# A change to a kernel

A Trainium2 kernel in raw Bass for eight cores. Each change is traced through the code before it is run; then its result is given, and at the end why.

## The inputs

From the reference program:

~~~python
D_MODEL = 1024
BATCH = 1
SEQ = 2048
DEPTH = 1
MIX_WIDTH = D_MODEL
ATTN_WIDTH = MIX_WIDTH // 2
POOL_WIDTH = MIX_WIDTH - ATTN_WIDTH
DIFF_HEADS = 4
DIFF_HEAD_DIM = ATTN_WIDTH // (2 * DIFF_HEADS)
DIFF_V_DIM = 2 * DIFF_HEAD_DIM
POOL_WINDOWS = (2, 4, 8, 16)
POOL_GROUPS = len(POOL_WINDOWS)
POOL_GROUP_DIM = POOL_WIDTH // POOL_GROUPS
MEM_LEN = 256
CROSS_HEADS = 4
CROSS_HEAD_DIM = D_MODEL // CROSS_HEADS
D_FF = 4 * D_MODEL
ROPE_THETA = 10000.0
EPS = 1e-6
Q_BLOCK = 128
NEG_INF = -1e30
IN_COLS = 3 * ATTN_WIDTH + POOL_WIDTH
kernel_name = 'hymba_diffattn_pool_crossmem_layer'
_drawn_inputs = setup_inputs
def setup_inputs(seed: int = 0) -> dict:
    key = jax.random.key(seed)
    ks = jax.random.split(key, 24)
    L, D = DEPTH, D_MODEL
    return {
        'x': jax.random.normal(ks[0], (BATCH, SEQ, D), jnp.float32),
        'mem': jax.random.normal(ks[1], (BATCH, MEM_LEN, D), jnp.float32),
        'norm_mix_pre': _gain(ks[2], (L, D)),
        'w_in': _nrm(ks[3], (L, D, IN_COLS), D),
        'lambda_q1': 0.1 * jax.random.normal(ks[4], (L, DIFF_HEAD_DIM), jnp.float32),
        'lambda_k1': 0.1 * jax.random.normal(ks[5], (L, DIFF_HEAD_DIM), jnp.float32),
        'lambda_q2': 0.1 * jax.random.normal(ks[6], (L, DIFF_HEAD_DIM), jnp.float32),
        'lambda_k2': 0.1 * jax.random.normal(ks[7], (L, DIFF_HEAD_DIM), jnp.float32),
        'subln_gain': _gain(ks[8], (L, DIFF_V_DIM)),
        'pool_w': _nrm(ks[9], (L, POOL_GROUPS, POOL_GROUP_DIM, POOL_GROUP_DIM), POOL_GROUP_DIM),
        'pool_scale': 1.0 + 0.1 * jax.random.normal(ks[10], (L, POOL_WIDTH), jnp.float32),
        'w_out': _nrm(ks[11], (L, MIX_WIDTH, D), MIX_WIDTH),
        'norm_mix_post': _gain(ks[12], (L, D)),
        'norm_cross_pre': _gain(ks[13], (L, D)),
        'norm_mem': _gain(ks[14], (L, D)),
        'w_cq': _nrm(ks[15], (L, D, D), D),
        'w_ckv': _nrm(ks[16], (L, D, 2 * D), D),
        'w_co': _nrm(ks[17], (L, D, D), D),
        'norm_cross_post': _gain(ks[18], (L, D)),
        'norm_mlp_pre': _gain(ks[19], (L, D)),
        'w_up': _nrm(ks[20], (L, D, D_FF), D),
        'w_down': _nrm(ks[21], (L, D_FF, D), D_FF),
        'norm_mlp_post': _gain(ks[22], (L, D)),
    }
def setup_inputs(seed=0):
    import zlib
    import numpy as np
    out = dict(_drawn_inputs(seed))
    spreads = {}
    factors = {'lambda_k1': 3.617,
     'lambda_q2': 3.838,
     'subln_gain': 5.472,
     'norm_mix_post': 3.946,
     'norm_cross_pre': 4.543,
     'norm_mem': 3.268,
     'norm_cross_post': 47.537,
     'norm_mlp_pre': 56.551,
     'norm_mlp_post': 85.33}
    for name, (base, spread) in spreads.items():
        noise = np.random.default_rng([zlib.crc32(name.encode()), seed]).standard_normal(out[name].shape)
        drawn = base * np.exp(spread * noise) if base else spread * noise
        out[name] = __import__('jax').numpy.asarray(drawn.astype(out[name].dtype))
    for name, factor in factors.items():
        out[name] = (out[name] * factor).astype(out[name].dtype)
    return out
~~~

## The kernel

This version passes the check below. Parts that the changes do not touch are left out, as marked.

~~~python
from contextlib import ExitStack
import math
import numpy as np
import concourse.bass as bass
from concourse import mybir
F32 = mybir.dt.float32
F32R = mybir.dt.float32r
ALU = mybir.AluOpType
ACT = mybir.ActivationFunctionType
AX = mybir.AxisListType
CORES = 8
P = 128
D = 1024
S = 2048
KD = D // P
TILES = S // P
X_HALVES = (slice(0, KD // 2), slice(KD // 2, KD))
HEADS = 4
HD = 64
# ... lines 20 to 27 left out
CH = 4
CHD = D // CH
MEM = 256
MT = MEM // P
# ... lines 32 to 34 left out
BANK = 512
TOK = 2 * P
UNIT = 2048
W_K, W_V, W_Q, W_U = range(4)
Q_AFTER, U_AFTER = 2, 3
ROTATIONS = [("k", t) for t in range(Q_AFTER + 1)] + [("q", 0), ("q", 1)] + [("k", t) for t in range(Q_AFTER + 1, TILES)]
ROTATION = {what: n for n, what in enumerate(ROTATIONS)}
MIX_ORDER = (2, 3, 0, 1)
FFU = FF // 256
STEPS = ([("ck", h) for h in range(CH)] + [("mix", n) for n in MIX_ORDER] + [("cv", 0), ("cv", 1)]
         + [("cq", h) for h in range(CH)] + [("cv", 2), ("cv", 3)] + [("co", n) for n in range(KD // 2)] + [("up", 0)]
         + [s for i in range(1, FFU) for s in (("up", i), ("down", i - 1))] + [("down", FFU - 1)])
# ... lines 47 to 53 stand in the diff
    return sum(raw_slot(i) == raw_slot(j) for i in range(j + 1))
# ... lines 55 to 75 stand in the diff
def chunk_before(at):
    return max((n for n in range(at) if CHUNK_BANK[n] == CHUNK_BANK[at]), default=None)
def combines_after(h, r, n):
    return h + 1 if r == 0 else HEADS + 2 * h + n // 2 + 1
# ... lines 80 to 92 left out
SQUARES = (KEY_ROWS[:Q_AFTER + 1] + [("own", n) for n in range(3)] + KEY_ROWS[Q_AFTER + 1:]
           + [(norm, r) for norm in ("mix_z", "mix_x", "co_z", "co_x", "mlp_z") for r in range(2)])
STAT = {what: n for n, what in enumerate(SQUARES)}
STATS = len(SQUARES)
NORM_STAT = STAT["mix_z", 0]
def product(pe, out, w_hi, w_lo, x_hi, x_lo, start, stop):
    pe.matmul(out, w_hi, x_lo, start=start, stop=False)
    pe.matmul(out, w_hi, x_hi, start=False, stop=False)
    return pe.matmul(out, w_lo, x_hi, start=False, stop=stop)
# ... lines 102 to 109 left out
def f32(ap):
    return ap.bitcast(F32)
def build(nc, a, out):
    with ExitStack() as stack:
        def sb(name, shape, dtype=F32):
# ... lines 115 to 118 left out
        first = (nc.sbuf_base + 31) // 32 * 32
        KEYS, VALUES, WORK, SIDE = (first + 4 * sum(sizes[:n]) for n in range(4))
        sb("regions", [P, sum(sizes)])
        def place(name, region, at, *shape, dtype=F32):
            return shaped(nc.alloc_sbuf_tensor_at(name, [P, int(np.prod(shape))], dtype, offset=region + 4 * at)[:, :], shape)
        def w_place(part, what, k):
            at = {"hi": 0, "lo": BANK}[part]
# ... lines 126 to 128 left out
        w_hi, w_lo = ([[w_place(part, what, k) for k in range(KD)] for what in range(4)] for part in ("hi", "lo"))
# ... lines 130 to 134 left out
        own_rows = place("own_rows", SIDE, 7680, 3, D)
        kst = place("kst", KEYS, 0, COMPS, TILES, P, dtype=F32R)
# ... lines 137 to 144 stand in the diff
        q1 = [place(f"q1_{r}", SIDE, 7680 + 2048 * r, 2, HEADS, P, dtype=F32R) for r in range(2)]
        q2 = [place(f"q2_{r}", SIDE, 8704 + 2048 * r, 2, HEADS, P, dtype=F32R) for r in range(2)]
# ... lines 147 to 158 left out
        d_hi = in_keys("d_hi", 4, 0, GROUPS, TOK, dtype=F32R)
        d_lo = in_keys("d_lo", 5, 0, GROUPS, TOK, dtype=F32R)
# ... lines 161 to 183 stand in the diff
        ckT_hi = place("ckT_hi", KEYS, 0, KD, MEM, dtype=F32R)
        ckT_lo = place("ckT_lo", KEYS, 2048, KD, MEM, dtype=F32R)
        cv_hi = place("cv_hi", KEYS, 4096, MT, D, dtype=F32R)
        cv_lo = place("cv_lo", KEYS, 6144, MT, D, dtype=F32R)
        at = sb("attention_small", [P, 256])
# ... lines 189 to 217 left out
        cos = [tables[:, HD * b:HD * (b + 1)] for b in range(2)]
        sin = [tables[:, HD * (2 + b):HD * (3 + b)] for b in range(2)]
        ident = sb("ident", [P, P])
        ones = sb("ones", [P, P])
        sub_gain = sb("sub_gain", [P, VD])
        gain_mix_pre = sb("gain_mix_pre", [P, KD])
        gain_mem = sb("gain_mem", [P, KD])
# ... lines 225 to 233 left out
        rstd = sb("rstd", [P, STATS])
# ... lines 235 to 239 left out
        ps = stack.enter_context(nc.psum_tensor("banks", [P, 8, BANK], F32))
# ... lines 241 to 249 left out
        ms_done, eps_done, rstd_done = sem("ms_done"), sem("eps_done"), sem("rstd_done")
        q_mm, u_mm, k_mm, v_mm = sem("q_mm"), sem("u_mm"), sem("k_mm"), sem("v_mm")
        diag_done, spread_mm, spread_copied = sem("diag_done"), sem("spread_mm"), sem("spread_copied")
        rope_step, rope_done = sem("rope_step"), sem("rope_done")
        qT_mm, q_hi_done, q_lo_done = sem("qT_mm"), sem("q_hi_done"), sem("q_lo_done")
        kT_mm, k_hi_done, k_lo_done = sem("kT_mm"), sem("k_hi_done"), sem("k_lo_done")
        x_raw_in, x_raw_1_in, x_row_in = sem("x_raw_in"), sem("x_raw_1_in"), sem("x_row_in")
        tables_in = [sem(f"tables_in{b}") for b in range(2)]
        x_hi_done, x_lo_done, v_copied = sem("x_hi_done"), sem("x_lo_done"), sem("v_copied")
# ... lines 259 to 262 left out
        mask_in, memT_in = sem("mask_in"), sem("memT_in")
        m_normed, mT_hi_done, mT_lo_done = sem("m_normed"), sem("mT_hi_done"), sem("mT_lo_done")
        scores_mm, chunk_maxed, shift_done, exp_done = (sem("scores_mm"), sem("chunk_maxed"), sem("shift_done"),
                                                        sem("exp_done"))
        factor_step, combined = sem("factor_step"), sem("combined")
        aT_mm, aT_copied, value_mm = sem("aT_mm"), sem("aT_copied"), sem("value_mm")
        o_copied, o_sq_done, o_mean_step, o_rstd_done, o_normed = (
            sem("o_copied"), sem("o_sq_done"), sem("o_mean_step"), sem("o_rstd_done"), sem("o_normed"))
        oT_mm, oT_hi_done, oT_lo_done = sem("oT_mm"), sem("oT_hi_done"), sem("oT_lo_done")
        raw_in = [sem(f"raw_in{s}") for s in range(RAWS + 1)]
        ring_hi_done, ring_lo_done, step_mm, half_mm = (sem("ring_hi_done"), sem("ring_lo_done"), sem("step_mm"),
                                                        sem("half_mm"))
        ck_hi_done, ck_lo_done = sem("ck_hi_done"), sem("ck_lo_done")
# ... lines 276 to 292 left out
        U_BANK = (3, 4, 5, 6)
# ... lines 294 to 300 stand in the diff
        TALL_BANK = {"ck": (2, 2, 2, 2), "cv": (6, 7, 4, 5), "cq": (4, 5, 6, 7), "up": (0, 1, 6, 7)}
# ... lines 302 to 316 left out
        def raw_rows(t):
            return x_raw_1 if t == 1 else x_raw
# ... lines 319 to 321 left out
        with nc.Block() as block:
            @block.sync
            def _(sp):
# ... lines 325 to 388 left out
                sp.wait_ge(x_lo_done, 2 * TILES)
# ... lines 390 to 403 stand in the diff
                for j in range(5):
                    unit_load(j)
                sp.wait_ge(scores_mm, TOTAL_CHUNKS)
# ... lines 407 to 426 left out
            def _(pool):
# ... lines 428 to 430 left out
                def inverse_rms(n, rows=P):
# ... lines 432 to 436 left out
                    pool.tensor_tensor(rstd[:rows, col], mean_eps[:rows, col], minus_half[:rows, 0:1], ALU.pow
                                       ).then_inc(rstd_done, 1)
                for n in range(NORM_STAT):
                    inverse_rms(n, 2 * HALO if n == STAT["own", 2] else P)
# ... lines 441 to 452 stand in the diff
                    pool.wait_ge(o_mean_step, 2 + 2 * h + 2)
# ... lines 454 to 478 left out
            def _(act):
# ... lines 480 to 491 left out
                def own_split(n):
                    ks = slice(2 * n, 2 * n + 2)
# ... lines 494 to 498 left out
                def row_square(what):
                    act.wait_ge(x_row_in, 16 * (KEY_ROWS.index(what) + 1))
                    square(STAT[what], x_row, x_row)
                def x_split(t):
                    if t == 1:
# ... lines 504 to 513 stand in the diff
                    for c in range(2):
# ... lines 515 to 519 left out
                def k_high(t):
                    act.wait_ge(kT_mm, t + 1)
                    for c in range(2):
                        part = slice(c * HD, (c + 1) * HD)
                        done = act.activation(kst[part, c:COMPS:2, t], by_block(ps[part, 2]), ACT.Copy)
                    done.then_inc(k_hi_done, 1)
                def value_copy(step):
                    n = VS[step]
                    act.wait_ge(aT_mm, n + 1)
                    if n >= 2:
                        act.wait_ge(value_mm, n - 1)
                    act.activation(aT(step), by_block(ps[:, AT_BANK]), ACT.Copy).then_inc(aT_copied, 1)
                def exps(row):
                    h, r, c = row
                    i = ROW[row]
                    act.wait_ge(shift_done, i + 1)
                    if c == 0 and h >= 2:
# ... lines 537 to 546 stand in the diff
                        bank = CHUNK_BANK[first_chunk(i) + n]
# ... lines 548 to 553 stand in the diff
                    act.activation(o_junk, o_n[:, r, h * VD:(h + 1) * VD], ACT.Square, accum_out=o_sq[:, r, h:h + 1]
                                   ).then_inc(o_sq_done, 1)
                def gap(t, what):
                    row, moved, _ = gap_after(t, what)
                    if moved:
                        value_copy(moved)
                    if row:
                        exps(row)
                def o_copy(h):
                    act.wait_ge(value_mm, VS[h, 1, 3] + 1)
                    act.activation(o_n[:, 1, h * VD:(h + 1) * VD], ps[:, O_BANK, :VD], ACT.Copy).then_inc(o_copied, 1)
                    act.wait_ge(o_copied, h + 2)
                    o_squares(1, h)
                def tall_high(kind, n, dst, done, scale=1.0):
                    act.wait_ge(step_mm, AT[kind, n] + 1)
# ... lines 569 to 582 stand in the diff
                act.wait_ge(const_done, 1)
                act.activation(minus_half[:], ones[:, :HEADS], ACT.Copy, scale=-0.5).then_inc(const_done, 1)
# ... lines 585 to 587 left out
                x_split(1)
# ... lines 589 to 607 stand in the diff
                        act.activation(own_rstd_b, ps[:, SPREAD_BANK, :OWN], ACT.Copy).then_inc(spread_copied, 1)
# ... lines 609 to 626 left out
                    if t == 6:
                        act.wait_ge(pooled_step, 3)
                        act.activation(d_hi, pooled.rearrange("p g r n -> p g (r n)"), ACT.Copy).then_inc(d_hi_done, 1)
                    if t == 7:
                        act.wait_ge(y_mm, 1)
                        for g in range(GROUPS):
                            done = act.activation(y_hi[:, g], ps[:, 6 + g // 2, g % 2 * TOK:(g % 2 + 1) * TOK],
# ... lines 634 to 656 stand in the diff
                    if late_keys(t - 1):
# ... lines 658 to 688 stand in the diff
                        o_copy(HEADS - 1)
# ... lines 690 to 783 left out
            def _(dve):
# ... lines 785 to 789 left out
                def own_low(n):
                    ks = slice(2 * n, 2 * n + 2)
                    dve.wait_ge(own_hi_done, n + 1)
                    dve.tensor_tensor(own_lo[:, ks], own_raw[:, ks], f32(own_hi[:, ks]), ALU.subtract
                                      ).then_inc(own_lo_done, 1)
# ... lines 795 to 801 stand in the diff
                    scale, half = rstd[:, stat:stat + 1], HD // 2
                    dve.wait_ge(rstd_done, stat + 1)
# ... lines 804 to 819 left out
                def q_low(r):
                    dve.wait_ge(q_hi_done, r + 1)
                    dve.wait_ge(q2_zeroed, 2)
                    for c in range(2):
                        part = slice(c * HD, (c + 1) * HD)
                        done = dve.scalar_tensor_tensor(q2[r][part, c], by_block(ps[part, Q_BANK[r]]), HD ** -0.5,
                                                        f32(q1[r][part, c]), ALU.mult, ALU.subtract)
                    done.then_inc(q_lo_done, 1)
                def k_low(t):
                    dve.wait_ge(k_hi_done, t + 1)
                    for c in range(2):
                        part, other = slice(c * HD, (c + 1) * HD), slice((1 - c) * HD, (2 - c) * HD)
                        done = dve.tensor_tensor(kst[other, c:COMPS:2, t], by_block(ps[part, 2]),
                                                 f32(kst[part, c:COMPS:2, t]), ALU.subtract)
                    done.then_inc(k_lo_done, 1)
# ... lines 835 to 864 left out
                def diagonal(target, stat, rows=P):
                    dve.wait_ge(rstd_done, stat + 1)
                    dve.tensor_scalar(target, ident[:rows, :rows], rstd[:rows, stat:stat + 1], None, ALU.mult
                                      ).then_inc(diag_done, 1)
# ... lines 869 to 887 left out
                def combine(h, r):
                    at = 3 * (HEADS * r + h)
# ... lines 890 to 894 left out
                    dve.wait_ge(factor_step, at + 2)
                    dve.tensor_scalar(factor[:, r, h:h + 1], inverse[:, r, h:h + 1], sums[:, r, h, 0:1], minus_lam[:],
                                      ALU.mult, ALU.mult).then_inc(factor_step, 1)
                    dve.wait_ge(factor_step, at + 3)
                    for n in range(0, CHUNKS[r], 2):
# ... lines 900 to 905 stand in the diff
                        row_max(row)
                    if what == W_K and t > FIRST_GAP and not late_keys(t - 1):
                        k_low(t - 1)
                    if row and row[2] == 1:
                        combine(row[0], 0)
                def normed(n):
                    return (0, slice(0, HEADS), 0) if n == 1 else (1, slice(n - 2, n - 1), n - 1)
                def o_mean_square(r, heads, at):
                    l0 = sums[:, r, heads, 0]
                    dve.scalar_tensor_tensor(o_eps[:, r, heads], l0, EPS, l0, ALU.mult, ALU.mult).then_inc(o_mean_step, 1)
                    dve.wait_ge(o_mean_step, 2 * at + 1)
                    dve.wait_ge(o_sq_done, HEADS * r + heads.stop)
                    dve.scalar_tensor_tensor(o_mean[:, r, heads], o_sq[:, r, heads], 1.0 / VD, o_eps[:, r, heads],
                                             ALU.mult, ALU.add).then_inc(o_mean_step, 1)
                def o_gain(r, heads, at):
                    dve.wait_ge(o_rstd_done, at + 1)
                    for h in range(heads.start, heads.stop):
                        mine = o_n[:, r, h * VD:(h + 1) * VD]
                        done = dve.scalar_tensor_tensor(mine, mine, o_rstd[:, r, h:h + 1], sub_gain[:], ALU.mult, ALU.mult)
                    done.then_inc(o_normed, 1)
                dve.wait_ge(gain_in, 16)
                x_low(0)
                w_low(W_K, range(KD // 2))
# ... lines 929 to 935 stand in the diff
                        w_low(W_U)
                        dve.wait_ge(small_in, 16 * 7)
                        dve.wait_ge(q_mm, KD)
                        for r in range(2):
                            rotate(ROTATION["q", r], Q_BANK[r], STAT["own", r], own_cos[:, r], own_sin[:, r])
# ... lines 941 to 956 stand in the diff
                        for n in range(4):
# ... lines 958 to 977 left out
                    if t == 7:
                        dve.wait_ge(y_hi_done, 1)
                        for g in range(GROUPS):
                            done = dve.scalar_tensor_tensor(
# ... lines 982 to 986 left out
                    gap(t, W_K)
# ... lines 988 to 1007 stand in the diff
                                      ).then_inc(ring_lo_done, 1)
                def tall_low(kind, n, dst, hi, hi_done, done, scale=1.0):
                    dve.wait_ge(hi_done, n + 1)
                    dve.scalar_tensor_tensor(dst, tall_bank(kind, n).rearrange("p (d s) -> p d s", d=2), scale, f32(hi),
# ... lines 1012 to 1032 stand in the diff
                    o_gain(*normed(n))
                    low(n + 1)
# ... lines 1035 to 1040 left out
                def add_normed(r, nth, kind, norm, gain, z, scale=1.0, between=None):
                    stat = STAT[norm, r]
# ... lines 1043 to 1146 left out
            def _(pe):
                def project(t, what, bank, done, ks=range(KD)):
                    for k in ks:
                        if what == W_K and k % (KD // 2) == 0:
# ... lines 1151 to 1163 stand in the diff
                        pe.wait_ge(w_lo_done, KD * W_Q + k + 1)
                        for r in range(2):
# ... lines 1166 to 1191 left out
                def k_transpose(t):
                    pe.wait_ge(rope_done, ROTATION["k", t] + 1)
                    if t:
                        pe.wait_ge(k_lo_done, t)
                    else:
                        pe.wait_ge(small_in, 16 * 7)
                    transpose_rotated(2, rotated[ROTATION["k", t] % 2]).then_inc(kT_mm, 1)
                def scores(row, ns=None):
                    h, r, c = row
                    i = ROW[row]
                    for n in ns or range(CHUNKS[r]):
                        at = first_chunk(i) + n
                        bank, before = CHUNK_BANK[at], chunk_before(at)
                        if before is not None:
# ... lines 1206 to 1211 stand in the diff
                def transpose(step):
                    h, r, n = step
                    s = VS[step]
                    pe.wait_ge(combined, combines_after(h, r, n))
# ... lines 1216 to 1230 left out
                def gap(t, what):
                    row, moved, used = gap_after(t, what)
                    if used:
                        values(used)
                    if row:
                        scores(row)
                    if moved:
                        transpose(moved)
                pe.wait_ge(const_done, 1)
                for _ in range(WARM_UP):
                    pe.matmul(ps[:, SPREAD_BANK, :P], ones[:], ones[:], start=True, stop=True)
# ... lines 1242 to 1248 stand in the diff
                        for r in range(2):
                            n = ROTATION["q", r]
                            pe.wait_ge(rope_done, n + 1)
# ... lines 1252 to 1277 stand in the diff
                        k_transpose(0)
# ... lines 1279 to 1289 left out
                    if t == FIRST_GAP:
                        pe.wait_ge(k_lo_done, FIRST_GAP)
# ... lines 1292 to 1297 stand in the diff
                def tall(kind, n, x_hi, x_lo, amid={}):
                    hi, lo = unit(AT[kind, n], KD)
                    for i in range(2):
                        cols = slice(i * P, (i + 1) * P)
                        for k in range(KD):
                            if (i, k) in amid:
                                amid[i, k]()
                            last = product(pe, tall_bank(kind, n)[:, i * TOK:(i + 1) * TOK], hi[:, k, cols], lo[:, k, cols],
                                           x_hi[:, k], x_lo[:, k], start=(k == 0), stop=(k == KD - 1))
                    last.then_inc(step_mm, 1)
# ... lines 1308 to 1328 left out
                def transpose_rows(norm, r, count_unit=False):
                    for _, bank, ks in xt_groups(norm, r):
                        pe.wait_ge(x_new, 4 * norm + 2 * r + ks[-1] // 4 + 1)
                        for i, k in enumerate(ks):
                            last = pe.transpose(ps[:, bank, i * P:(i + 1) * P], x_own[:, r, k * P:(k + 1) * P], ident[:])
                            if count_unit and k == 0:
                                last.then_inc(step_mm, 1)
                        last.then_inc(xT_mm, 1)
                def differences(h, ns):
                    for n in ns:
                        step = (h, 1, n)
# ... lines 1340 to 1363 stand in the diff
                wide("mix", MIX_ORDER[0], y_hi, y_lo, MIX_ORDER[0] % 2 * 2, True)
                pe.wait_ge(o_normed, HEADS + 1)
                pe.wait_ge(ck_lo_done, CH)
# ... lines 1367 to 1496 left out
    cos, sin = rope_tables()
# ... lines 1498 to 1534 left out
~~~

## The check

Each version is built for the chip and then run in the instruction-level simulator with its race detector on. The run must end, and the outputs must be finite and agree with the reference within bounds. A version can fail by a data race, a semaphore race, a deadlock, NaN or inf, wrong values, a read of memory that it has not written, or a refusal by the build. The simulator fills memory that was never written with NaN and refuses most reads of bytes that still belong to an earlier tile.

## Change 1, to the kernel above

~~~diff
--- before.py
+++ after.py
@@ -47,7 +47,8 @@
 AT = {step: s for s, step in enumerate(STEPS)}
 RING = 4
 RAWS = 3
-EARLY_RAWS = (3, 0, 1, 0, 1)
+EARLY_RAWS = (2, 3, 2, 3, 2, 3)
+KEY_SLOT = RING + 1
 def raw_slot(j):
     return EARLY_RAWS[j] if j < len(EARLY_RAWS) else j % RAWS
 def raw_uses(j):
@@ -55,21 +56,23 @@
 def ring_slot(j):
     if j >= AT["up", 0]:
         return (j - AT["up", 0] - 1) % (RING + 1)
-    return 2 + j % 2 if j < CH else j % RING
+    if j < CH:
+        return 3 if j % 2 else KEY_SLOT
+    return j % RING
 ROWS = [(h, r, c) for r in range(2) for h in range(HEADS) for c in range(2)]
 ROW = {row: i for i, row in enumerate(ROWS)}
 CHUNKS = (2, 4)
 A_CHUNKS = 2 * HEADS * CHUNKS[0]
 TOTAL_CHUNKS = A_CHUNKS + 2 * HEADS * CHUNKS[1]
 AT_BANK, O_BANK = 6, 7
-A_BANKS, FIRST_BANKS, B_BANKS = (3, 4, 5), (3, 4, 5, 0, AT_BANK, O_BANK, 1, 3), (4, 5, 0, 1, 3)
+A_BANKS, FIRST_BANKS, B_BANKS = (3, 4, 5), (5, 0, 3, 4, AT_BANK, 2, 5, 0), (4, 1, 3, 5, 0)
 CHUNK_BANK = ([A_BANKS[n % len(A_BANKS)] for n in range(A_CHUNKS)] + list(FIRST_BANKS)
               + [B_BANKS[n % len(B_BANKS)] for n in range(TOTAL_CHUNKS - A_CHUNKS - len(FIRST_BANKS))])
 VALUE_STEPS = [(h, r, n) for r in range(2) for h in range(HEADS) for n in range(CHUNKS[r])]
 VS = {step: n for n, step in enumerate(VALUE_STEPS)}
 A_STEPS = VS[0, 1, 0]
 WARM_UP = 14
-LAST_VALUES = 5
+TAIL = TILES - 3
 FIRST_GAP = 8
 def first_chunk(i):
     return sum(CHUNKS[r] for _, r, _ in ROWS[:i])
@@ -137,8 +140,9 @@
         v_all = place("v_all", VALUES, 0, TILES, AW)
         x_raw = place("x_raw", SIDE, 0, KD, P)
         x_raw_1 = place("x_raw_1", VALUES, 0, KD, P)
-        x_hi = [place(f"x_hi{b}", SIDE, 2048 + 2048 * b, KD, P, dtype=F32R) for b in range(2)]
-        x_lo = [place(f"x_lo{b}", SIDE, 3072 + 2048 * b, KD, P, dtype=F32R) for b in range(2)]
+        x_at = (2048, 4096, 7680)
+        x_hi = [place(f"x_hi{b}", SIDE, at, KD, P, dtype=F32R) for b, at in enumerate(x_at)]
+        x_lo = [place(f"x_lo{b}", SIDE, at + 1024, KD, P, dtype=F32R) for b, at in enumerate(x_at)]
         x_row = place("x_row", SIDE, 1024, D)
         rotated = [place(f"rotated{b}", SIDE, 6144 + BANK * b, COMPS, HD) for b in range(2)]
         rope_b = place("rope_b", SIDE, 7168, COMPS, HD)
@@ -161,23 +165,23 @@
         pw_raw = in_keys("pw_raw", 6, 0, GROUPS, P)
         pw_hi = in_keys("pw_hi", 6, BANK, GROUPS, P, dtype=F32R)
         pw_lo = in_keys("pw_lo", 7, 0, GROUPS, P, dtype=F32R)
-        mem_diag = place("mem_diag", SIDE, 7680, 2, P)
-        mem_rstd_b = place("mem_rstd_b", SIDE, 7936, MEM)
+        mem_diag = place("mem_diag", WORK, 6144, 2, P)
+        mem_rstd_b = place("mem_rstd_b", WORK, 6400, MEM)
         o_n = place("o_n", SIDE, 8192, 2, AW)
         o_junk = place("o_junk", SIDE, 9216, VD)
         keys_tail = place("keys_tail", KEYS, 0, COMPS, S)[:, :, S - BANK:]
         e0_a = [keys_tail[:, 2 * b:2 * b + 2] for b in range(2)]
         e1_a = keys_tail[:, 4:6]
         aT_a = [by_block(keys_tail[:, 6 + s]) for s in range(2)]
-        e0_b = [place(f"e0_b{b}", SIDE, 4096 * (1 - b), 4, BANK) for b in range(2)]
-        e1_b = place("e1_b", SIDE, 2048, 4, BANK)
+        e0_b = [place(f"e0_b{b}", region, 0, 4, BANK) for b, region in enumerate((WORK, SIDE))]
+        e1_b = place("e1_b", WORK, 2048, 4, BANK)
         aT_b = [place(f"aT_b{s}", SIDE, 6144 + BANK * s, 4, P) for s in range(2)]
         mem_raw = place("mem_raw", SIDE, 0, KD, MEM)
         mT_hi = place("mT_hi", WORK, 4096, KD, MEM, dtype=F32R)
         mT_lo = place("mT_lo", WORK, 6144, KD, MEM, dtype=F32R)
         raws = [place(f"raws{s}", *at, UNIT) for s, at in
                 enumerate(((WORK, 8192), (WORK, 10240), (SIDE, 4096), (SIDE, 2048)))]
-        ring_place = ((KEYS, 8192), (KEYS, 12288), (WORK, 0), (WORK, 12288), (WORK, 4096))
+        ring_place = ((KEYS, 8192), (KEYS, 12288), (WORK, 0), (WORK, 12288), (WORK, 4096), (WORK, 8192))
         ring_hi = [place(f"ring_hi{s}", region, at, UNIT, dtype=F32R) for s, (region, at) in enumerate(ring_place)]
         ring_lo = [place(f"ring_lo{s}", region, at + UNIT, UNIT, dtype=F32R)
                    for s, (region, at) in enumerate(ring_place)]
@@ -294,7 +298,9 @@
         Q_BANK = (6, 7)
         SPREAD_BANK = 7
         def k_bank(t):
-            return 5 if t == 1 else 0
+            return {1: 5, TILES - 2: 3, TILES - 1: 4}.get(t, 0)
+        def x_buffer(t):
+            return 2 if t == TILES - 1 else t % 2
         def v_bank(t):
             return 4 if t == 1 else 1
         WIDE_BANK = {"mix": (0, 4), "co": (6, 0), "down": (2, 4)}
@@ -390,14 +396,12 @@
                 sp.wait_ge(ms_done, NORM_STAT)
                 sp.dma_start(mem_raw, a["memT"]).then_inc(memT_in, 16)
                 def unit_load(j):
-                    if j == 0:
-                        sp.wait_ge(v_mm, TILES - 1)
-                    elif j <= 2:
-                        sp.wait_ge(v_mm, TILES)
-                    elif j <= 4:
+                    if j <= 1:
+                        sp.wait_ge(v_mm, TILES - 2 + j)
+                    elif j <= 5:
                         sp.wait_ge(ring_lo_done, j - 1)
-                    elif j == 5:
-                        sp.wait_ge(aT_mm, VS[2, 1, 3] + 1)
+                    elif j <= 7:
+                        sp.wait_ge(step_mm, CH - 1)
                     else:
                         sp.wait_ge(ring_lo_done, j - RAWS + 1)
                     sp.dma_start(raws[raw_slot(j)], a["stream"][j]).then_inc(raw_in[raw_slot(j)], 16)
@@ -441,12 +445,6 @@
                     if n == STAT["own", 2]:
                         for r in range(2):
                             pool.memset(f32(q2[r]), 0.0).then_inc(q2_zeroed, 1)
-                pool.wait_ge(mT_hi_done, 1)
-                pool.tensor_tensor(mT_lo[:, :KD // 2], mem_raw[:, :KD // 2], f32(mT_hi[:, :KD // 2]), ALU.subtract
-                                   ).then_inc(mT_lo_done, 1)
-                pool.wait_ge(ring_hi_done, 1)
-                pool.tensor_tensor(ring_lo[ring_slot(0)], raws[raw_slot(0)], f32(ring_hi[ring_slot(0)]), ALU.subtract
-                                   ).then_inc(ring_lo_done, 1)
                 pool.wait_ge(o_mean_step, 2)
                 pool.tensor_tensor(o_rstd[:, 0], o_mean[:, 0], minus_half[:], ALU.pow).then_inc(o_rstd_done, 1)
                 for h in range(HEADS):
@@ -504,10 +502,12 @@
                         act.wait_ge(x_raw_1_in, 16)
                     else:
                         act.wait_ge(x_raw_in, 16 * max(t, 1))
-                    if t >= 2:
+                    if t == TILES - 1:
+                        act.wait_ge(scores_mm, A_CHUNKS)
+                    elif t >= 2:
                         act.wait_ge(v_mm, t - 1)
                     for ks in X_HALVES:
-                        act.activation(x_hi[t % 2][:, ks], raw_rows(t)[:, ks], ACT.Copy).then_inc(x_hi_done, 1)
+                        act.activation(x_hi[x_buffer(t)][:, ks], raw_rows(t)[:, ks], ACT.Copy).then_inc(x_hi_done, 1)
                 def q_high(r):
                     act.wait_ge(qT_mm, r + 1)
                     act.wait_ge(ms_done, STAT["own", 2] + 1)
@@ -537,10 +537,8 @@
                         act.wait_ge(aT_mm, VS[h - 2, r, CHUNKS[r] - 1] + 1)
                     if c == 1 and h:
                         act.wait_ge(combined, combines_after(h - 1, r, CHUNKS[r] - 1))
-                    if (h, r, c) == (0, 1, 0):
-                        act.wait_ge(v_mm, TILES)
-                    if (h, r, c) == (0, 1, 1):
-                        act.wait_ge(ring_lo_done, 1)
+                    if (h, r) == (0, 1):
+                        act.wait_ge(k_mm, TILES)
                     if (h, r, c) == (1, 1, 0):
                         act.wait_ge(mT_lo_done, 2)
                     for n in range(CHUNKS[r]):
@@ -548,6 +546,16 @@
                         act.activation((e0(h, r) if c == 0 else e1(r))[:, n], ps[:, bank], ACT.Exp,
                                        bias=minus_max[:, i:i + 1], accum_out=part_sum[:, 2 * h + r, c, n:n + 1]
                                        ).then_inc(exp_done, 1)
+                def v_copy(t):
+                    act.wait_ge(v_mm, t + 1)
+                    stat = STAT["key", t]
+                    act.wait_ge(rstd_done, stat + 1)
+                    act.activation(v_all[:, t], ps[:, v_bank(t)], ACT.Copy, scale=rstd[:, stat:stat + 1]).then_inc(v_copied, 1)
+                def m_high(n):
+                    ks = slice(n * 4, n * 4 + 4)
+                    act.wait_ge(m_normed, n * 4 + 4)
+                    act.wait_ge(k_mm, TILES)
+                    act.activation(mT_hi[:, ks], mem_raw[:, ks], ACT.Copy).then_inc(mT_hi_done, 1)
                 def o_squares(r, h):
                     if r or h:
                         act.wait_ge(o_sq_done, HEADS * r + h)
@@ -569,14 +577,15 @@
                     act.activation(dst, tall_bank(kind, n), ACT.Copy, scale=scale).then_inc(done, 1)
                 def split(j):
                     act.wait_ge(raw_in[raw_slot(j)], 16 * raw_uses(j))
-                    if j == 0:
-                        act.wait_ge(k_mm, TILES)
-                    elif j == 1:
+                    if j <= 1:
                         act.wait_ge(v_mm, TILES)
                     elif j < CH:
                         act.wait_ge(step_mm, j - 1)
                     elif j < CH + 2:
                         act.wait_ge(scores_mm, first_chunk(ROW[j - 2, 1, 1] + 1))
+                    elif j == CH + 2:
+                        act.wait_ge(combined, combines_after(HEADS - 1, 1, 3))
+                        act.wait_ge(aT_mm, VS[2, 1, 3] + 1)
                     else:
                         act.wait_ge(step_mm, j - RING + (j < AT["up", 0]))
                     act.activation(ring_hi[ring_slot(j)], raws[raw_slot(j)], ACT.Copy).then_inc(ring_hi_done, 1)
@@ -589,19 +598,19 @@
                 w_split(W_K, range(KD // 2, KD))
                 row_square(("key", 0))
                 w_split(W_V)
-                for t in range(TILES):
+                for t in range(TAIL):
                     if t == Q_AFTER:
                         w_split(W_Q)
                         row_square(("key", t))
                     if t == U_AFTER:
                         w_split(W_U)
                         row_square(("key", t))
-                    if 1 <= t < TILES - 1:
+                    if 1 <= t:
                         x_split(t + 1)
                     if t == Q_AFTER + 1:
                         for r in range(2):
                             q_high(r)
-                    if Q_AFTER < t < TILES - 1:
+                    if Q_AFTER < t:
                         row_square(("key", t + 1))
                     if t == U_AFTER + 1:
                         act.wait_ge(spread_mm, 1)
@@ -634,23 +643,7 @@
                                                   ACT.Copy, scale=pool_scale[:, g:g + 1])
                         done.then_inc(y_hi_done, 1)
                     gap(t, W_K)
-                    if t == TILES - 2:
-                        act.wait_ge(spread_mm, 2)
-                        act.activation(mem_rstd_b, ps[:, AT_BANK, :MEM], ACT.Copy).then_inc(spread_copied, 1)
-                    if t == TILES - 1:
-                        act.wait_ge(k_mm, TILES)
-                        for n in range(2):
-                            ks = slice(n * 4, n * 4 + 4)
-                            act.wait_ge(m_normed, n * 4 + 4)
-                            act.activation(mT_hi[:, ks], mem_raw[:, ks], ACT.Copy).then_inc(mT_hi_done, 1)
-                            if n == 0:
-                                k_high(t - 1)
-                        split(0)
-                        k_high(t)
-                    act.wait_ge(v_mm, t + 1)
-                    stat = STAT["key", t]
-                    act.wait_ge(rstd_done, stat + 1)
-                    act.activation(v_all[:, t], ps[:, v_bank(t)], ACT.Copy, scale=rstd[:, stat:stat + 1]).then_inc(v_copied, 1)
+                    v_copy(t)
                     if t == 0:
                         row_square(("key", 1))
                     gap(t, W_V)
@@ -658,31 +651,48 @@
                         k_high(t - 1)
                     if ("mem", t + 1 - MEM_AFTER) in STAT:
                         row_square(("mem", t + 1 - MEM_AFTER))
-                    if t == TILES - 2:
-                        act.wait_ge(value_mm, A_STEPS)
-                        act.activation(o_n[:, 0], ps[:, O_BANK], ACT.Copy).then_inc(o_copied, 1)
+                x_split(TILES - 2)
+                row_square(("key", TILES - 2))
+                gap(TAIL, W_K)
+                x_split(TILES - 1)
+                row_square(("key", TILES - 1))
+                k_high(TILES - 4)
+                k_high(TILES - 3)
+                k_high(TILES - 2)
+                act.wait_ge(spread_mm, 2)
+                act.activation(mem_rstd_b, ps[:, AT_BANK, :MEM], ACT.Copy).then_inc(spread_copied, 1)
+                v_copy(TILES - 3)
+                k_high(TILES - 1)
+                m_high(0)
+                exps((0, 1, 0))
+                v_copy(TILES - 2)
+                m_high(1)
+                exps((0, 1, 1))
+                v_copy(TILES - 1)
+                act.wait_ge(value_mm, A_STEPS)
+                act.activation(o_n[:, 0], ps[:, O_BANK], ACT.Copy).then_inc(o_copied, 1)
+                split(0)
+                for h in range(1, HEADS + 1):
+                    if h == HEADS:
+                        split(HEADS)
+                        tall_high("ck", h - 1, ckT_hi[:, 2 * h - 2:2 * h], ck_hi_done)
+                    value_copy((h - 1, 1, 0))
+                    if h >= 2:
+                        o_copy(h - 2)
+                    value_copy((h - 1, 1, 1))
+                    if h == 1:
                         act.wait_ge(o_copied, 1)
                         for head in range(HEADS):
                             o_squares(0, head)
-                for h in range(HEADS + 1):
-                    if h:
-                        value_copy((h - 1, 1, 0))
-                        if h >= 2:
-                            o_copy(h - 2)
-                        value_copy((h - 1, 1, 1))
                     if h < HEADS:
                         exps((h, 1, 0))
-                        if h:
-                            split(h + 1)
                         exps((h, 1, 1))
-                        if h == 0:
-                            split(1)
-                        if h == 0:
+                        split(h)
+                        if h == 1:
                             act.wait_ge(scores_mm, first_chunk(ROW[0, 1, 1] + 1))
-                        tall_high("ck", h, ckT_hi[:, 2 * h:2 * h + 2], ck_hi_done)
-                    if h:
-                        value_copy((h - 1, 1, 2))
-                        value_copy((h - 1, 1, 3))
+                        tall_high("ck", h - 1, ckT_hi[:, 2 * h - 2:2 * h], ck_hi_done)
+                    value_copy((h - 1, 1, 2))
+                    value_copy((h - 1, 1, 3))
                 for j in range(HEADS + 1, HEADS + 4):
                     split(j)
                     if j == HEADS + 1:
@@ -795,7 +805,7 @@
                 def x_low(t):
                     for n, ks in enumerate(X_HALVES):
                         dve.wait_ge(x_hi_done, 2 * t + n + 1)
-                        dve.tensor_tensor(x_lo[t % 2][:, ks], raw_rows(t)[:, ks], f32(x_hi[t % 2][:, ks]), ALU.subtract
+                        dve.tensor_tensor(x_lo[x_buffer(t)][:, ks], raw_rows(t)[:, ks], f32(x_hi[x_buffer(t)][:, ks]), ALU.subtract
                                           ).then_inc(x_lo_done, 1)
                 def rotate(n, bank, stat, cos_t, sin_t):
                     source = ps[:, bank].rearrange("p (c d) -> p c d", d=HD)
@@ -900,6 +910,14 @@
                         mine = e0(h, r)[:, n:n + 2]
                         dve.scalar_tensor_tensor(mine, e1(r)[:, n:n + 2], factor[:, r, h:h + 1], mine,
                                                  ALU.mult, ALU.add).then_inc(combined, 1)
+                def rotate_key(t):
+                    dve.wait_ge(k_mm, t + 1)
+                    dve.wait_ge(tables_in[t % 2], 32 * (t // 2 + 1))
+                    rotate(ROTATION["k", t], k_bank(t), STAT["key", t], cos[t % 2], sin[t % 2])
+                def m_norm(ks):
+                    for k in ks:
+                        dve.scalar_tensor_tensor(mem_raw[:, k], mem_raw[:, k], gain_mem[:, k:k + 1], mem_rstd_b,
+                                                 ALU.mult, ALU.mult).then_inc(m_normed, 1)
                 def gap(t, what):
                     row, _, _ = gap_after(t, what)
                     if row:
@@ -929,7 +947,7 @@
                 x_low(1)
                 w_low(W_K, range(KD // 2, KD))
                 w_low(W_V)
-                for t in range(TILES):
+                for t in range(TAIL):
                     if t == Q_AFTER:
                         w_low(W_Q)
                     if t == U_AFTER:
@@ -941,16 +959,14 @@
                         diagonal(diag[:, 0], STAT["own", 0])
                         diagonal(diag[:, 1], STAT["own", 1])
                         diagonal(diag[:2 * HALO, 2, :2 * HALO], STAT["own", 2], 2 * HALO)
-                    if 1 <= t < TILES - 1:
+                    if 1 <= t:
                         x_low(t + 1)
                     if t == U_AFTER + 1:
                         u_scale()
                     if t == Q_AFTER + 1:
                         for r in range(2):
                             q_low(r)
-                    dve.wait_ge(k_mm, t + 1)
-                    dve.wait_ge(tables_in[t % 2], 32 * (t // 2 + 1))
-                    rotate(ROTATION["k", t], k_bank(t), STAT["key", t], cos[t % 2], sin[t % 2])
+                    rotate_key(t)
                     if 1 <= t <= FIRST_GAP:
                         k_low(t - 1)
                     if t == 1:
@@ -988,20 +1004,30 @@
                     gap(t, W_V)
                     if late_keys(t - 1):
                         k_low(t - 1)
-                    if t == TILES - 3:
-                        for n in range(MT):
-                            diagonal(mem_diag[:, n], STAT["mem", n])
-                    if t == TILES - 2:
-                        dve.wait_ge(memT_in, 16)
-                        dve.wait_ge(spread_copied, 2)
-                        for k in range(KD):
-                            dve.scalar_tensor_tensor(mem_raw[:, k], mem_raw[:, k], gain_mem[:, k:k + 1], mem_rstd_b,
-                                                     ALU.mult, ALU.mult).then_inc(m_normed, 1)
-                dve.wait_ge(mT_hi_done, 2)
-                dve.tensor_tensor(mT_lo[:, KD // 2:], mem_raw[:, KD // 2:], f32(mT_hi[:, KD // 2:]), ALU.subtract
-                                  ).then_inc(mT_lo_done, 1)
+                x_low(TILES - 2)
+                rotate_key(TILES - 3)
+                x_low(TILES - 1)
+                rotate_key(TILES - 2)
+                k_low(TILES - 4)
+                rotate_key(TILES - 1)
+                k_low(TILES - 3)
+                for n in range(MT):
+                    diagonal(mem_diag[:, n], STAT["mem", n])
                 row_max((0, 1, 0), range(2))
+                k_low(TILES - 2)
+                row_max((0, 1, 0), (2,))
+                dve.wait_ge(memT_in, 16)
+                dve.wait_ge(spread_copied, 2)
+                m_norm(range(KD // 2))
                 k_low(TILES - 1)
+                row_max((0, 1, 0), (3,))
+                m_norm(range(KD // 2, KD))
+                row_max((0, 1, 1))
+                for n in range(2):
+                    ks = slice(n * 4, n * 4 + 4)
+                    dve.wait_ge(mT_hi_done, n + 1)
+                    dve.tensor_tensor(mT_lo[:, ks], mem_raw[:, ks], f32(mT_hi[:, ks]), ALU.subtract).then_inc(mT_lo_done, 1)
+                combine(0, 1)
                 def low(j):
                     dve.wait_ge(ring_hi_done, j + 1)
                     dve.tensor_tensor(ring_lo[ring_slot(j)], raws[raw_slot(j)], f32(ring_hi[ring_slot(j)]), ALU.subtract
@@ -1012,21 +1038,16 @@
                                              ALU.mult, ALU.subtract).then_inc(done, 1)
                 def ck_low(h):
                     tall_low("ck", h, ckT_lo[:, 2 * h:2 * h + 2], ckT_hi[:, 2 * h:2 * h + 2], ck_hi_done, ck_lo_done)
-                for h in range(HEADS):
-                    row_max((h, 1, 0), {0: range(2, 4), 1: (3,)}.get(h))
-                    if h:
-                        ck_low(h - 1)
-                    if h == 1:
-                        low(1)
-                    if h:
-                        o_mean_square(*normed(h))
+                low(0)
+                for h in range(1, HEADS):
+                    row_max((h, 1, 0))
+                    o_mean_square(*normed(h))
                     row_max((h, 1, 1))
-                    if h:
-                        o_gain(*normed(h))
-                        low(h + 1)
-                    else:
-                        row_max((1, 1, 0), range(3))
+                    o_gain(*normed(h))
                     combine(h, 1)
+                    low(h)
+                    ck_low(h - 1)
+                low(HEADS)
                 ck_low(HEADS - 1)
                 for n in range(HEADS, HEADS + 2):
                     o_mean_square(*normed(n))
@@ -1151,13 +1172,20 @@
                             pe.wait_ge(x_lo_done, 2 * t + 2 * k // KD + 1)
                         if t == 0:
                             pe.wait_ge(w_lo_done, KD * what + k + 1)
-                        last = product(pe, ps[:, bank], x_hi[t % 2][:, k], x_lo[t % 2][:, k], w_hi[what][k], w_lo[what][k],
+                        last = product(pe, ps[:, bank], x_hi[x_buffer(t)][:, k], x_lo[x_buffer(t)][:, k], w_hi[what][k], w_lo[what][k],
                                        start=(k == 0), stop=(k == KD - 1))
                     if ks[-1] == KD - 1:
                         last.then_inc(done, 1)
                 def keys(t):
-                    pe.wait_ge(rope_done, ROTATION["k", t - 1 if t > 2 else 0] + 1)
+                    if t < TILES - 2:
+                        pe.wait_ge(rope_done, ROTATION["k", t - 1 if t > 2 else 0] + 1)
+                    else:
+                        pe.wait_ge(exp_done, A_CHUNKS)
                     project(t, W_K, k_bank(t), k_mm)
+                def vals(t, ks=range(KD)):
+                    if t > 1:
+                        pe.wait_ge(v_copied, t)
+                    project(t, W_V, v_bank(t), v_mm, ks)
                 def queries():
                     for k in range(KD):
                         pe.wait_ge(own_lo_done, k // 2 + 1)
@@ -1206,6 +1234,8 @@
                             pe.wait_ge(exp_done, before + 1)
                         if i == ROW[0, 1, 0]:
                             pe.wait_ge(k_lo_done, 4 * n + 4)
+                            if bank == k_bank(TILES - 2):
+                                pe.wait_ge(rope_done, ROTATION["k", TILES - 2] + 1)
                         keys = kst[:, 2 * h + c, 4 * n:4 * n + 4]
                         pe.matmul(ps[:, bank], q1[r][:, c, h], keys, start=True, stop=False)
                         pe.matmul(ps[:, bank], q2[r][:, c, h], keys, start=False, stop=True).then_inc(scores_mm, 1)
@@ -1242,7 +1272,7 @@
                 for ks in (range(KD // 2), range(KD // 2, KD)):
                     for t in range(2):
                         project(t, W_K, k_bank(t), k_mm, ks)
-                for t in range(TILES):
+                for t in range(TAIL):
                     if t > 1:
                         keys(t)
                     if t == Q_AFTER + 1:
@@ -1252,26 +1282,11 @@
                             transpose_rotated(Q_BANK[r], rotated[n % 2]).then_inc(qT_mm, 1)
                     elif t >= 2 and not late_keys(t - 1):
                         k_transpose(t - 1)
-                    if t == TILES - 2:
-                        pe.wait_ge(diag_done, 3 + MT)
-                        pe.wait_ge(aT_copied, A_STEPS)
-                        for n in range(MT):
-                            last = pe.matmul(ps[:, AT_BANK, n * P:(n + 1) * P], ones[:], mem_diag[:, n],
-                                             start=True, stop=True)
-                        last.then_inc(spread_mm, 1)
                     if t == FIRST_GAP:
                         pe.wait_ge(q_lo_done, 2)
                         pe.wait_ge(y_lo_done, 1)
                     gap(t, W_K)
-                    if t > 1:
-                        pe.wait_ge(v_copied, t)
-                    if t < TILES - 1:
-                        project(t, W_V, v_bank(t), v_mm)
-                    else:
-                        scores((0, 1, 0), range(3))
-                        project(t, W_V, v_bank(t), v_mm, range(KD - LAST_VALUES))
-                        k_transpose(t)
-                        project(t, W_V, v_bank(t), v_mm, range(KD - LAST_VALUES, KD))
+                    vals(t)
                     if t == Q_AFTER:
                         queries()
                     if t == 1:
@@ -1292,6 +1307,32 @@
                     gap(t, W_V)
                     if late_keys(t - 1):
                         k_transpose(t - 1)
+                first, second = range(KD // 2), range(KD // 2, KD)
+                keys(TILES - 3)
+                gap(TAIL, W_K)
+                keys(TILES - 2)
+                gap(TAIL, W_V)
+                k_transpose(TILES - 4)
+                keys(TILES - 1)
+                k_transpose(TILES - 3)
+                vals(TILES - 3, first)
+                k_transpose(TILES - 2)
+                pe.wait_ge(diag_done, 3 + MT)
+                pe.wait_ge(aT_copied, A_STEPS)
+                for n in range(MT):
+                    last = pe.matmul(ps[:, AT_BANK, n * P:(n + 1) * P], ones[:], mem_diag[:, n], start=True, stop=True)
+                last.then_inc(spread_mm, 1)
+                scores((0, 1, 0), range(3))
+                vals(TILES - 3, second)
+                k_transpose(TILES - 1)
+                vals(TILES - 2, first)
+                scores((0, 1, 0), (3,))
+                pe.wait_ge(spread_copied, 2)
+                pe.wait_ge(k_lo_done, TILES)
+                scores((0, 1, 1), range(2))
+                vals(TILES - 2, second)
+                scores((0, 1, 1), range(2, 4))
+                vals(TILES - 1)
                 def unit(s, blocks):
                     pe.wait_ge(ring_lo_done, s + 1)
                     return (w.rearrange("p (k n) -> p k n", k=blocks) for w in (ring_hi[ring_slot(s)], ring_lo[ring_slot(s)]))
@@ -1340,24 +1381,21 @@
                         transpose(step)
                         if VS[step] > A_STEPS:
                             values(VALUE_STEPS[VS[step] - 1])
-                pe.wait_ge(rope_done, len(ROTATIONS))
-                pe.wait_ge(spread_copied, 2)
-                pe.wait_ge(o_copied, 1)
-                scores((0, 1, 0), (3,))
-                scores((0, 1, 1), range(2))
                 pe.wait_ge(v_copied, TILES)
-                scores((0, 1, 1), (2,))
                 pe.wait_ge(mT_lo_done, 2)
-                pe.wait_ge(k_lo_done, TILES)
-                tall("ck", 0, mT_hi, mT_lo, {(0, KD // 2): lambda: scores((0, 1, 1), (3,)),
-                                             (1, 0): lambda: scores((1, 1, 0), range(3))})
                 for h in range(1, HEADS):
-                    scores((h, 1, 0), (3,) if h == 1 else None)
-                    differences(h - 1, (0, 1))
+                    scores((h, 1, 0))
+                    differences(h - 1, (0,) if h == 1 else (0, 1))
                     scores((h, 1, 1))
-                    pe.wait_ge(ck_lo_done, h)
-                    tall("ck", h, mT_hi, mT_lo)
+                    if h == 1:
+                        differences(0, (1,))
+                        pe.wait_ge(exp_done, first_chunk(ROW[0, 1, 1] + 1))
+                    else:
+                        pe.wait_ge(ck_lo_done, h - 1)
+                    tall("ck", h - 1, mT_hi, mT_lo)
                     differences(h - 1, (2, 3))
+                pe.wait_ge(ck_lo_done, HEADS - 1)
+                tall("ck", HEADS - 1, mT_hi, mT_lo)
                 differences(HEADS - 1, range(CHUNKS[1]))
                 values(VALUE_STEPS[-1])
                 pe.wait_ge(exp_done, TOTAL_CHUNKS)
~~~

### Trace

1. Hunks in order.
- Constants: `EARLY_RAWS` becomes (2,3,2,3,2,3); `KEY_SLOT` 5; `ring_slot` gives 5,3,5,3 for j 0..3; `FIRST_BANKS` (5,0,3,4,6,2,5,0), `B_BANKS` (4,1,3,5,0); `TAIL` 13.
- SBUF: third x buffer at SIDE 7680; `mem_diag`, `mem_rstd_b` to WORK 6144/6400; `e0_b`, `e1_b` to WORK 0, SIDE 0, WORK 2048; ring slot 5 at WORK 8192.
- Banks: `k_bank(14)`=3, `k_bank(15)`=4; `x_buffer`.
- sync: waits of `unit_load`. Pool: its half of `mT_lo` and the whole ring low of unit 0 removed.
- ACT: `x_split` wait, `exps` waits, `v_copy`, `m_high`, `split` waits, tail and head loop reordered.
- DVE: `rotate_key`, `m_norm`, tail, head loop.
- PE: `keys`, `vals`, tail, `scores` wait, head loop with one-step `differences`.

2. x buffer 2. It covers SIDE 7680..9727, the bytes of `q1[0]` and `q2[0]`. Can the r=0 scores still read them? `x_split(15)` has `act.wait_ge(scores_mm, A_CHUNKS)`, 16, which is every r=0 chunk. `o_n` (8192..9215) is written after `v_copy(15)`, which waits `v_mm` 16, so PE has finished with the buffer. Closed. Buffer 0 for tile 14 waits `v_mm` 13; tile 12 was its last user.

3. `mem_diag` in WORK 6144. The allocation of the weights is left out. The old `split(0)` into WORK 0 waited `k_mm` and the one into WORK 12288 waited `v_mm`, which fits W_K below 8192 and W_V above. DVE writes `mem_diag` after `rotate_key(15)`, which waits `k_mm` 16. `mT_lo` overlays `mem_rstd_b`; DVE writes it after both `m_norm` halves have read it. `e0_b[0]` and `e1_b` wait `k_mm` 16 through `(h, r) == (0, 1)`. Closed.

4. Raw loads. j=0 writes SIDE 4096 (x buffer 1, last tile 13) at `v_mm` 14; j=1 writes SIDE 2048 (buffer 0, last tile 14) at `v_mm` 15. j=2..5 wait `ring_lo_done` j-1, the previous use of the slot. j=6, 7 write WORK 8192/10240 over ring slot 5 and wait `step_mm` 3, after ck 2, the last reader. `split(6)` over WORK 0..4095 waits the last combine and `aT_mm` of (2,1,3). Ordered.

5. Tail on PE, up to `vals(TILES - 1)`. Rotation 14 needs at most the transpose of tile 12, issued after `keys(14)`. `k_transpose(13)` needs `k_lo_done` 13, and DVE runs `k_low(12)` before `rotate_key(15)`. `k_transpose(15)` needs `k_low(14)`, which follows `row_max((0,1,0), range(2))`, fed by the scores already issued. `scores((0,1,0), (3,))` needs `k_lo_done` 16; ACT reaches `k_high(15)` after `v_copy(13)`, whose `v_mm` 14 PE has given. Chunks 22 and 23 (banks 5, 0) need `exp_done` 17 and 18; ACT gives them in `exps((0,1,0))`. `v_copy(14)` needs `v_mm` 15, issued before those chunks. Does anything close a circle here? No. The bodies of `gap_after` and `row_max` are left out. The tail drops the DVE gap calls for tile 13 and ACT's W_V one; the printed lines do not show whether a needed one is missing.

6. PSUM in the tail. Bank 0 for chunk 17 held k13, and `k_transpose(13)` has already waited its rotation. Bank 3 for chunk 18 has the explicit `rope_done` wait. Bank 4 for chunk 19 held k15, waited by `k_transpose(15)`. Bank 6 for chunk 20 waits `spread_copied` 2; bank 2 for chunk 21 waits `k_lo_done` 16. Bank 1 for chunk 25 waits `v_copied` 16. `tall("ck", 0)` in bank 2 waits `exp_done` 24. All close.

7. Head loop, h=1, PE. State on entry: `scores_mm` 24, `aT_mm` 8 (A_STEPS), `exp_done` reaching 24 with `exps((0,1,1))`. The lines are:
`scores((h, 1, 0))`: chunks 24..27, banks 4,1,3,5. The earlier chunks are 19, none, 18, 22, so the waits are at most `exp_done` 23. It runs.
`differences(h - 1, (0,) if h == 1 else (0, 1))`: step (0,1,0) alone, `VS`=8; its combine stands on DVE before `low(0)`. `aT_mm` becomes 9.
`scores((h, 1, 1))`: chunks 28..31. Chunk 28 has index 4 in `B_BANKS`, bank 0; its predecessor is 23, so it needs `exp_done` 24. Chunk 29 has index 5, 5 % 5 = 0, bank 4; `chunk_before(29)` is 24, so `pe.wait_ge(exp_done, before + 1)` is `exp_done` 25.
`differences(0, (1,))`, which raises `aT_mm` to 10, follows only after that.

8. Who gives `exp_done` 25? Only the first chunk of `exps((1,1,0))` on ACT. ACT at h=1 issues `value_copy((h - 1, 1, 0))`, then `value_copy((h - 1, 1, 1))`, then `exps((h, 1, 0))`. The second value copy has n = `VS[0,1,1]` = 9 and `act.wait_ge(aT_mm, n + 1)`, that is 10. PE has given 9. Its engine queue is strict FIFO, by the Trainium skill's PSUM page, so the exps cannot pass it.

9. Can `aT_mm` reach 10 otherwise? The increment stands in left-out lines, but every wait on it counts one per value step: `n + 1` here, `VS[...] + 1` in `exps` and `split`. If (0,1,0) gave two, those counts would be false in the earlier rows too. The gaps carry r=0 steps only, as `differences` begins at (0,1,0) with `VS` = A_STEPS. On PE, MATMULs start and complete in program order; only LDWEIGHTS can be pulled ahead, so the later transpose does not overtake chunk 29. The order before the change had `differences(h - 1, (0, 1))` ahead of `scores((h, 1, 1))`, so `aT_mm` 10 came before the wait on `exp_done`.

10. Does the circle recur? For h=2, `differences(1, (0, 1))` precedes the second scores row, so both copies are served. Only h=1 has the split form. DVE also stops: `row_max((1,1,1))` needs all of chunks 28..31.

11. Weighing. Storage and bank moves close on their waits, and no earlier race appears in the printed lines. The cycle in steps 7 and 8 is fixed by program order: PE waits `exp_done` 25 before giving `aT_mm` 10, and ACT waits `aT_mm` 10 before giving `exp_done` 25. It holds on every schedule, so the forecast is that the run stops in the h=1 trip of the head loop.

Verdict before the run: it deadlocks (chance of passing: 4 in 100).

### Result

The version deadlocked.

~~~text
DeadlockException: Deadlock detected!
simulate(): machine quiescent with 35 timeline(s) still parked — deadlock:
  core 0 I-1044: parked on SemWait { wait: SyncWait { sync_type: semaphore, id: 176, ant_name: Some("aT_mm"), wait_mode: sem_ge_imm, wait_value: Some(10), wait_reg: None }, receive_overhead_ns: 4 }
  core 0 I-2093: parked on SemWait { wait: SyncWait { sync_type: semaphore, id: 180, ant_name: Some("o_sq_done"), wait_mode: sem_ge_imm, wait_value: Some(4), wait_reg: None }, receive_overhead_ns: 7 }
  core 0 I-381: parked on SemWait { wait: SyncWait { sync_type: semaphore, id: 192, ant_name: Some("ring_lo_done"), wait_mode: sem_ge_imm, wait_value: Some(2), wait_reg: None }, receive_overhead_ns: 0 }
[cut]
~~~

## Trying a fix

Steps 7 and 8 of the trace found this fault. The message's `aT_mm` 10 is ACT's second value copy at h=1. The cut list omits PE's wait. `o_sq_done` 4 is DVE in `o_mean_square(*normed(1))`; `ring_lo_done` 2 is sync in `unit_load(3)`. Only chunk 28 may precede `differences(0, (1,))`.

~~~diff
--- before.py
+++ after.py
@@ -1386,10 +1386,13 @@
                 for h in range(1, HEADS):
                     scores((h, 1, 0))
-                    differences(h - 1, (0,) if h == 1 else (0, 1))
-                    scores((h, 1, 1))
                     if h == 1:
+                        differences(0, (0,))
+                        scores((1, 1, 1), (0,))
                         differences(0, (1,))
+                        scores((1, 1, 1), range(1, CHUNKS[1]))
                         pe.wait_ge(exp_done, first_chunk(ROW[0, 1, 1] + 1))
                     else:
+                        differences(h - 1, (0, 1))
+                        scores((h, 1, 1))
                         pe.wait_ge(ck_lo_done, h - 1)
                     tall("ck", h - 1, mT_hi, mT_lo)
~~~

Chunk 28 needs only `exp_done` 24, so `aT_mm` 10 now precedes the wait for 25. ACT then reaches `exps((1, 1, 0))`, whose first three counts serve chunks 29 to 31. The h=2 and h=3 trips and `ck` 3 also close in the printed waits. No storage or count total changes. The risk is a second fault behind the stop: a race in reused banks or raw slots, or a wait in the left-out loads and value steps. Chance of passing: 77 in 100.

The patched version passed the check.

The pass confirms that splitting the row ends the stop and that no fault lay behind it in this run; the patched version was not run on a chip. It is a cure. Chunks 29 to 31 now follow the second transpose, a part of the early issue given up.

## Why change 1 failed

A PE wait must not need a count that ACT gives only after a count PE issues later. Both queues keep their order: the Trainium skill's "PSUM — Partial Sum Buffer" says that ScalarE queues are strict FIFO and that MATMULs complete in program order. Before the change, `differences(h - 1, (0, 1))` ahead of the second row protected these lines.

A chip would hang too (not run).

The trace in hindsight. The forecast was right, with the real cause: steps 7 and 8 decided it. Step 10 is false in "DVE also stops: `row_max((1,1,1))` needs all of chunks 28..31". DVE stops earlier, in `o_mean_square(*normed(1))`, since ACT runs `o_squares(0, head)` only after `value_copy((0, 1, 1))`.

Step 5 left open the unprinted `gap_after`. That ACT got as far as its second value copy of the head loop settles that the tail does not hang in this run, and the patched version passes with that tail. Step 9 leaned on the left-out `transpose` body for one increment per step; the message and the pass are consistent with it. Steps 3 and 4 rest partly on left-out placement, in which the passing run found no fault.

To carry over. When PE or ACT work is reordered or PSUM banks are reassigned, recompute `chunk_before` for every chunk. Then check that ACT can reach the `exp_done` count that the chunk needs without a count that PE gives only later, such as that of a transpose. Here the order alone was enough: chunk 29 follows chunk 24 in bank 4 under the old bank tables too.
